# A change to a kernel

A Trainium2 kernel in Tile. Each change is traced through the code before it is run; then its result is given, and at the end why.

## The inputs

From the reference program:

~~~python
D_MODEL = 1024
BATCH = 1
SEQ = 1024
DEPTH = 1
CONV_WIDTH = 512
CONV_K = 3
N_HEADS = 8
HEAD_DIM = 64
ATTN_WIDTH = N_HEADS * HEAD_DIM
Q_BLOCK = 128
N_GROUPS = 4
EXPERTS_PER_GROUP = 8
N_EXPERTS = N_GROUPS * EXPERTS_PER_GROUP
TOP_K_IN_GROUP = 2
D_EXPERT = 256
EPS = 1e-6
IN_COLS = 3 * CONV_WIDTH + 3 * ATTN_WIDTH + N_HEADS + 2 * D_MODEL
kernel_name = "hybrid_shortconv_fox_hmoe_block"
_drawn_inputs = setup_inputs
def setup_inputs(seed: int = 0) -> dict:
    key = jax.random.key(seed)
    ks = jax.random.split(key, 22)
    f32 = jnp.float32
    L = DEPTH
    def nrm(k, shape, scale):
        return jax.random.normal(k, shape, f32) * scale
    return {
        "x": nrm(ks[0], (BATCH, SEQ, D_MODEL), 1.0),
        "c": nrm(ks[1], (BATCH, D_MODEL), 1.0),
        "w_ada": nrm(ks[2], (L, D_MODEL, 6 * D_MODEL), 0.5 * D_MODEL ** -0.5),
        "b_ada": nrm(ks[3], (L, 6 * D_MODEL), 0.02),
        "norm1_w": 1.0 + nrm(ks[4], (L, D_MODEL), 0.02),
        "w_in": nrm(ks[5], (L, D_MODEL, IN_COLS), D_MODEL ** -0.5),
        "b_forget": 4.0 + nrm(ks[6], (L, N_HEADS), 0.5),
        "conv_w": nrm(ks[7], (L, CONV_K, CONV_WIDTH), CONV_K ** -0.5),
        "q_norm_w": 1.0 + nrm(ks[8], (L, HEAD_DIM), 0.02),
        "k_norm_w": 1.0 + nrm(ks[9], (L, HEAD_DIM), 0.02),
        "w_out_conv": nrm(ks[10], (L, CONV_WIDTH, D_MODEL), CONV_WIDTH ** -0.5),
        "w_out_attn": nrm(ks[11], (L, ATTN_WIDTH, D_MODEL), ATTN_WIDTH ** -0.5),
        "w_o": nrm(ks[12], (L, D_MODEL, D_MODEL), D_MODEL ** -0.5),
        "norm2_w": 1.0 + nrm(ks[13], (L, D_MODEL), 0.02),
        "w_router_group": nrm(ks[14], (L, D_MODEL, N_GROUPS), D_MODEL ** -0.5),
        "b_router_group": nrm(ks[15], (L, N_GROUPS), 0.01),
        "w_router_expert": nrm(ks[16], (L, D_MODEL, N_EXPERTS), D_MODEL ** -0.5),
        "b_router_expert": nrm(ks[17], (L, N_EXPERTS), 0.01),
        "w_gate": nrm(ks[18], (L, N_EXPERTS, D_MODEL, D_EXPERT), D_MODEL ** -0.5),
        "w_up": nrm(ks[19], (L, N_EXPERTS, D_MODEL, D_EXPERT), D_MODEL ** -0.5),
        "w_down": nrm(ks[20], (L, N_EXPERTS, D_EXPERT, D_MODEL), D_EXPERT ** -0.5),
    }
def setup_inputs(seed=0):
    import zlib
    import numpy as np
    out = dict(_drawn_inputs(seed))
    spreads = {}
    factors = {'norm1_w': 5.763,
     'b_forget': 43.936,
     'q_norm_w': 64.0,
     'k_norm_w': 64.0,
     'norm2_w': 28.457,
     'b_router_group': 200.0,
     'b_router_expert': 64.0}
    for name, (base, spread) in spreads.items():
        noise = np.random.default_rng([zlib.crc32(name.encode()), seed]).standard_normal(out[name].shape)
        drawn = base * np.exp(spread * noise) if base else spread * noise
        out[name] = __import__('jax').numpy.asarray(drawn.astype(out[name].dtype))
    for name, factor in factors.items():
        out[name] = (out[name] * factor).astype(out[name].dtype)
    return out
~~~

## The kernel

This version passes the check below. Parts that the changes do not touch are left out, as marked.

~~~python
from contextlib import ExitStack, contextmanager
import numpy as np
import concourse.bacc as bacc
import concourse.bass as bass
import concourse.tile as tile
from concourse import mybir
from concourse.bass import ds
from concourse.bass_utils import run_bass_kernel_spmd
from concourse.masks import make_identity
F32 = mybir.dt.float32
F32R = mybir.dt.float32r
BF16 = mybir.dt.bfloat16
# ... lines 13 to 17 left out
PSUM = bass.MemoryType.PSUM
DRAM = bass.MemoryType.DRAM
P = 128
D = 1024
S = 1024
KC = D // P
TB = S // P
NH = 8
DH = 64
NE = 32
# ... lines 28 to 43 left out
def plan_room():
    fill = [t for t, n in RAW_ROOM for _ in range(n)]
    ring = [t for t in fill if t not in SPLIT_ROOM]
    free = [(0.0, t) for t, n in SPLIT_ROOM.items() if t not in fill for _ in range(n)]
    pairs, split, done = [], 0.0, 10.0
    for i in range(NCHUNK):
        if piece_of(i) in WHOLE:
            done += 4 / 3
            if i < len(fill) and fill[i] in SPLIT_ROOM:
                free.append((done, fill[i]))
            continue
        got = []
        for _ in range(2):
            got.append(min(free))
            free.remove(got[-1])
        split = max(split, got[-1][0]) + 1
        done = max(done + 1, split + 2 / 3)
        if i < len(fill) and fill[i] in SPLIT_ROOM:
            free.append((split, fill[i]))
        for _, t in got:
            free.append((done, t))
            pairs.append(t)
    return fill, ring, pairs
class Builder:
    def __init__(self, tc, a, out):
        self.tc, self.nc, self.a, self.out = tc, tc.nc, a, out
    def split(self, shape, src, lo_eng=None):
        nc = self.nc
        pool, tag, bufs = self.rawp
        raw = pool.tile(shape, F32, name=tag, tag=tag, bufs=bufs)
        nc.sync.dma_start(out=raw, in_=src)
        hi = self.wp.tile(shape, F32R, name="wphi", tag="wphi", bufs=4)
        lo = self.wp.tile(shape, F32R, name="wplo", tag="wplo", bufs=4)
        nc.scalar.activation(hi, raw, AF.Copy)
        (lo_eng or nc.vector).tensor_tensor(out=lo, in0=raw, in1=hi.bitcast(F32), op=ALU.subtract)
        return hi, lo
# ... lines 80 to 92 left out
    def build(self):
        tc, nc = self.tc, self.nc
        with ExitStack() as ctx:
            self.const = ctx.enter_context(tc.tile_pool(name="const", bufs=1))
            self.dram = ctx.enter_context(tc.tile_pool(name="scr", bufs=1, space=DRAM))
            self.setup()
            self.hp = tc.alloc_tile_pool(name="hp", bufs=4, side="left", reuse_waits="tile")
            self.hT = []
            for th in range(2):
                hi = self.hp.tile([P, KC, 512], F32R, name=f"hhi{th}", tag="H")
                lo = self.hp.tile([P, KC, 512], F32R, name=f"hlo{th}", tag="H")
                self.hT.append((hi, lo))
# ... lines 105 to 112 left out
    def setup(self):
        nc, c, a = self.nc, self.const, self.a
        self.ident = c.tile([P, P], F32, name="ident")
        make_identity(nc, self.ident)
# ... lines 117 to 130 left out
        nc.vector.tensor_copy(self.identb, self.ident)
# ... lines 132 to 151 left out
        self.d_f = d.tile([NH, S], F32, name="d_f")
# ... lines 153 to 161 left out
    def silu_c(self, pool):
# ... lines 163 to 166 left out
        nc.scalar.activation(sg, cb, AF.Sigmoid)
# ... lines 168 to 170 left out
    def load_wa(self, which, idx):
        n = self.a[which].shape[-1]
        return [self.split([P, 2, n], self.a[which][idx, k2]) for k2 in range(4)]
    def start(self):
        tc, nc, a = self.tc, self.nc, self.a
        self.wp = tc.alloc_tile_pool(name="wp", bufs=4, side="right", reuse_waits="tile")
        self.sgp = tc.alloc_tile_pool(name="sgp", bufs=1, side="right", reuse_waits="tile")
        self.stage_tile = self.sgp.tile([P, 4 * (S + 2)], F32, name="stage", tag="pa0")
        self.qvp = tc.alloc_tile_pool(name="qvp", bufs=1, side="right", reuse_waits="tile")
        self.rawp = (self.qvp, "waraw", 1)
        with tc.tile_pool(name="st", bufs=1, side="left", reuse_waits="tile") as sp, \
                tc.tile_pool(name="stps", bufs=8, space=PSUM, reuse_waits="tile") as pp:
# ... lines 183 to 190 left out
            xs, ada, ws, accs = [], {}, [], []
            def load_x(n):
                for tb in range(len(xs), len(xs) + n):
                    src = a["x"][tb * P:(tb + 1) * P, :]
                    if tb < 4:
                        xs.append(self.stage(tb, D))
                        nc.sync.dma_start(out=xs[tb], in_=src)
                    else:
                        xs.append(ld(src))
            rs = []
            def factors(pair):
# ... lines 202 to 205 left out
                rs.append(self.rstd(sp, ss, 2, 1.0 / D, f"x{pair}"))
            def norm(pair):
                r = rs[pair]
                for b in range(2):
# ... lines 210 to 212 left out
                    for q in range(2):
                        ps = pp.tile([P, 512], F32, name="stp", tag="stp")
                        for j in range(4):
                            nc.tensor.transpose(ps[:, j * P:(j + 1) * P],
                                                x[:, (4 * q + j) * P:(4 * q + j + 1) * P], self.ident)
                        dst = xnT[:, 4 * q:4 * q + 4, tb * P:(tb + 1) * P]
                        src = ps.rearrange("p (j t) -> p j t", j=4)
                        if q == 0:
                            nc.scalar.activation(dst, src, AF.Copy)
# ... lines 222 to 224 left out
            def load_w(kc):
                ada[kc] = [ld(a["w_ada"][blk]) for blk in (8 + kc, kc)]
                if kc % 2 == 0:
                    ws.append(self.split([P, 2, 392], a["w_q0"][0, kc // 2],
                                         lo_eng=nc.vector if kc < 2 else nc.gpsimd))
            def modulation(kc):
                for wt, blk in zip(ada[kc], (8 + kc, kc)):
# ... lines 232 to 234 left out
            def first(kc, th):
                hi, lo = self.hT[th]
                h = xnT[:, kc, th * 512:(th + 1) * 512]
                nc.scalar.activation(h, h, AF.Identity, scale=g1[:, kc:kc + 1], bias=self.mod[:, kc:kc + 1])
                nc.scalar.activation(hi[:, kc, :], h, AF.Copy)
                eng = nc.vector if th else nc.gpsimd
                eng.tensor_tensor(out=lo[:, kc, :], in0=h, in1=hi[:, kc, :].bitcast(F32), op=ALU.subtract)
                w = ws[kc // 2]
                for tb in range(4 * th, 4 * th + 4):
                    if kc == 0:
                        accs.append(pp.tile([P, 512], F32, name="stp", tag="stp"))
                    self.mm3(accs[tb][:, 0:392], tb, kc, w[0][:, kc % 2, :], w[1][:, kc % 2, :])
            for step in START.split():
# ... lines 248 to 251 left out
            self.z = self.qvp.tile([P, TB, NH], F32, name="z")
# ... lines 253 to 258 left out
    def mm3(self, ps, tb, kc, wh, wl):
        nc = self.nc
        hi, lo = self.hT[tb // 4]
        sl = slice((tb % 4) * P, (tb % 4 + 1) * P)
        nc.tensor.matmul(ps, hi[:, kc, sl], wh, start=(kc == 0), stop=False)
        nc.tensor.matmul(ps, hi[:, kc, sl], wl, start=False, stop=False)
        nc.tensor.matmul(ps, lo[:, kc, sl], wh, start=False, stop=(kc == KC - 1))
# ... lines 266 to 269 left out
    def qkv_evac(self, tb, ps):
        nc = self.nc
        nc.scalar.activation(self.qk[tb // 4][:, tb % 4, :], ps[:, 0:256], AF.Copy)
        vp = ps[:, 256:384].rearrange("p (h d) -> p h d", h=2)
        nc.scalar.activation(self.v[:, tb, :, 0:DH], vp, AF.Copy)
        nc.vector.tensor_tensor(out=self.v[:, tb, :, DH:P], in0=vp, in1=self.v[:, tb, :, 0:DH].bitcast(F32),
                                op=ALU.subtract)
    def forget(self):
        nc, ap = self.nc, self.atp
        n = NH * TB
        z = self.z.rearrange("p t h -> p (t h)")
        buf = ap.tile([P, S], F32, name="fgt", tag="p7")
        t = {k: buf[:, i * n:(i + 1) * n] for i, k in enumerate(("a", "e", "s", "t", "p", "lf", "tot", "f"))}
# ... lines 283 to 295 left out
        ps = self.aps.tile([P, 512], F32, name="fps", tag="T", bufs=2)
        nc.tensor.matmul(ps[:, 0:n], self.tri, t["lf"], start=True, stop=True)
        nc.tensor.matmul(ps[:, n:2 * n], self.ones, t["lf"], start=True, stop=True)
        tot = t["tot"].rearrange("p (t h) -> p t h", h=NH)
        nc.vector.memset(tot[:, 0, :], 0.0)
        for tb in range(1, TB):
            nc.vector.tensor_tensor(out=tot[:, tb, :], in0=ps[:, n + NH * tb - NH:n + NH * tb], in1=tot[:, tb - 1, :],
                                    op=ALU.add)
        nc.vector.tensor_tensor(out=t["f"], in0=ps[:, 0:n], in1=t["tot"], op=ALU.add)
        pt = self.aps.tile([P, 512], F32, name="fpt", tag="T", bufs=2)
        nc.tensor.transpose(pt[0:n, 0:P], t["f"], self.ident)
        fr = ap.tile([n, P], F32, name="fgr", tag="y")
        nc.scalar.activation(fr, pt[0:n, 0:P], AF.Copy)
        for tb in range(TB):
            nc.sync.dma_start(out=self.d_f[:, tb * P:(tb + 1) * P], in_=fr[tb * NH:(tb + 1) * NH, :])
# ... lines 311 to 314 left out
    def qk_begin(self):
        ap = self.atp
        self.q1 = [ap.tile([P, S], F32R, name="q1", tag="q1", bufs=3) for _ in range(2)]
        self.k12 = [ap.tile([P, 2, S], F32R, name="k12", tag="k12", bufs=3) for _ in range(2)]
    def qk_finish(self, th):
        nc, ap, q1, k12 = self.nc, self.atp, self.q1, self.k12
        st = self.qk[th]
        sq = self.stage(2 + th, S).rearrange("p (t c) -> p t c", t=4)
        nc.gpsimd.tensor_tensor(out=sq, in0=st, in1=st, op=ALU.mult)
        ss = ap.tile([P, 16], F32, name="ssq", tag="ssq", bufs=2)
        nc.vector.tensor_reduce(ss, sq.rearrange("p t (g d) -> p (t g) d", d=DH), axis=AX.X, op=ALU.add)
        r = self.rstd(ap, ss, 16, 1.0 / DH, "qk")
        sv = st.rearrange("p t (g d) -> p (t g) d", d=DH)
        nc.vector.tensor_tensor(out=sv, in0=sv, in1=r.unsqueeze(2).to_broadcast([P, 16, DH]), op=ALU.mult)
        cs = slice(th * 512, (th + 1) * 512)
        for which, wv in ((0, self.wq), (1, self.wk)):
            ps = self.aps.tile([P, 512], F32, name="qkT", tag="T", bufs=2)
            for t in range(4):
                nc.tensor.transpose(ps[:, t * P:(t + 1) * P], st[:, t, which * P:(which + 1) * P], self.ident)
            for j in range(2):
                own = slice(j * DH, (j + 1) * DH)
                oth = slice((1 - j) * DH, (2 - j) * DH)
                if which == 0:
                    hi, lo = q1[j][own, cs], q1[j][oth, cs]
                else:
                    hi, lo = k12[j][own, 0, cs], k12[j][own, 1, cs]
                nc.scalar.activation(hi, ps[own, :], AF.Copy, scale=wv[own, :])
                nc.vector.scalar_tensor_tensor(lo, ps[own, :], wv[own, :], hi.bitcast(F32),
                                               op0=ALU.mult, op1=ALU.subtract)
        for j in range(2):
# ... lines 345 to 350 stand in the diff
        for g in range(2):
            prob = []
            for i in range(4 * g, 4 * g + 4):
                n = (i + 1) * P
                m = ap.tile([P, 2], F32, name="m", tag="m", bufs=4)
                su = ap.tile([P, 1], F32, name="su", tag="su", bufs=4)
                pr = ap.tile([P, n], F32, name=f"p{i}", tag=f"p{i}", bufs=1)
                for b, c0 in enumerate(range(0, n, 512)):
                    w = min(512, n - c0)
                    sps = pp.tile([P, 512], F32, name="sps", tag="S", bufs=3)
                    diag = c0 + 512 >= n
                    wm = max(256, w)
                    for part in range(2):
                        nc.tensor.matmul(sps[:, 0:wm], q1[:, i * P:(i + 1) * P], k12[:, part, c0:c0 + wm],
                                         start=(part == 0), stop=(part == 1 and not diag))
                    if diag:
                        nc.tensor.matmul(sps[:, w - P:w], self.identb, self.maskb, start=False, stop=True)
                    nc.vector.tensor_tensor_reduce(out=pr[:, c0:c0 + w], in0=sps[:, 0:w], in1=fk[:, c0:c0 + w],
                                                   scale=1.0, scalar=m[:, 0:1] if b else 3.0e38, op0=ALU.add,
                                                   op1=ALU.min, accum_out=m[:, b:b + 1])
                nc.scalar.activation(pr, pr, AF.Exp, bias=m[:, b:b + 1], scale=-1.0, accum_out=su)
# ... lines 372 to 393 stand in the diff
            eng = nc.gpsimd if h == NH - 1 else nc.sync
# ... lines 395 to 400 stand in the diff
            if hp > 0:
                w = self.load_wa("w_qkv", hp - 1)
                self.qkv_begin()
                self.qk_begin()
                for tb in range(TB):
                    ps = self.aps.tile([P, 512], F32, name="qkvp", tag="A", bufs=2)
                    for kc in range(KC):
                        wh, wl = w[kc // 2]
                        self.mm3(ps[:, 0:384], tb, kc, wh[:, kc % 2, :], wl[:, kc % 2, :])
                    self.qkv_evac(tb, ps)
                    if tb % 4 == 3:
                        self.qk_finish(tb // 4)
            else:
                self.qk_begin()
                self.forget()
                for th in range(2):
                    self.qk_finish(th)
            self.conv(hp)
# ... lines 419 to 426 stand in the diff
    def projT(self, ps, th, w):
        nc = self.nc
        hi, lo = self.hT[th]
        for kc in range(KC):
            wh, wl = w(kc)
            nc.tensor.matmul(ps, wh, hi[:, kc, :], start=(kc == 0), stop=False)
            nc.tensor.matmul(ps, wh, lo[:, kc, :], start=False, stop=False)
            nc.tensor.matmul(ps, wl, hi[:, kc, :], start=False, stop=(kc == KC - 1))
    def conv(self, cc):
        nc = self.nc
        w = self.load_wa("w_conv", cc)
        u, r = self.stage(2, S + 2), self.stage(3, S)
        nc.vector.memset(u[:, 0:2], 0.0)
        for m in range(3):
            for th in range(2):
                ps = self.aps.tile([P, 512], F32, name="cps", tag="A", bufs=2)
                self.projT(ps, th, lambda kc: tuple(x[:, kc % 2, m * P:(m + 1) * P] for x in w[kc // 2]))
                us = u[:, 2 + th * 512:2 + (th + 1) * 512]
                if m == 0:
                    nc.scalar.activation(us, ps, AF.Copy)
                elif m == 1:
                    nc.vector.tensor_tensor(out=us, in0=ps, in1=us, op=ALU.mult)
                else:
                    rs = r[:, th * 512:(th + 1) * 512]
                    nc.vector.tensor_tensor(out=rs, in0=ps, in1=rs, op=ALU.mult)
                    nc.sync.dma_start(out=self.d_ya[cc * P:(cc + 1) * P, th * 512:(th + 1) * 512], in_=rs)
            if m == 1:
                nc.scalar.activation(r, u[:, 0:S], AF.Copy, scale=self.cw[:, cc, 0:1])
# ... lines 455 to 457 left out
    def load_y(self, src, th, hi, lo, pool, tag, bufs):
        nc = self.nc
        sv = src.rearrange("(k p) t -> p k t", p=P)
        for k in (0, 2):
            raw = pool.tile([P, 2, 512], F32, name="yraw", tag=tag, bufs=bufs)
            nc.sync.dma_start(out=raw, in_=sv[:, k:k + 2, th * 512:(th + 1) * 512])
            nc.scalar.activation(hi[:, k:k + 2, :], raw, AF.Copy)
            nc.vector.tensor_tensor(out=lo[:, k:k + 2, :], in0=raw, in1=hi[:, k:k + 2, :].bitcast(F32),
                                    op=ALU.subtract)
        return hi, lo
    def proj_y(self, ps, y, wt, c0):
        nc = self.nc
        for k in range(4):
            wh, wl = (x[:, k, c0:c0 + P] for x in wt)
            nc.tensor.matmul(ps, wh, y[0][:, k, :], start=(k == 0), stop=False)
            nc.tensor.matmul(ps, wh, y[1][:, k, :], start=False, stop=False)
            nc.tensor.matmul(ps, wl, y[0][:, k, :], start=False, stop=(k == 3))
    def conv_out(self):
        nc, a = self.nc, self.a
        self.pa0 = self.stage_tile[:, 0:KC * 512].rearrange("p (k t) -> p k t", k=KC)
        hi = self.qvp.tile([P, 4, 512], F32R, name="yhi", tag="v", bufs=2)
        lo = self.atp.tile([P, 4, 512], F32R, name="ylo", tag="k12", bufs=3)
        y = self.load_y(self.d_ya, 0, hi, lo, self.wp, "wplo", 4)
        for dc in range(KC):
            wt = self.split([P, 4, P], a["w_oc"][dc // 2][:, :, dc % 2 * P:(dc % 2 + 1) * P])
            ps = self.aps.tile([P, 512], F32, name="ops", tag="A", bufs=2)
            self.proj_y(ps, y, wt, 0)
# ... lines 485 to 498 stand in the diff
        mg = tc.alloc_tile_pool(name="mg", bufs=1, side="right", reuse_waits="tile")
        self.mgp = mg
        row = [mg.tile([P, D], F32, name="row", tag="row", bufs=2) for _ in range(2)]
        pa = [self.pa0, mg.tile([P, KC, 512], F32, name="pa1", tag="pa1")]
        self.rawp = (mg, "wpraw", 3)
        self.opp = tc.alloc_tile_pool(name="opp", bufs=4, space=PSUM, side="right", reuse_waits="tile")
        pp = tc.alloc_tile_pool(name="cps", bufs=2, space=PSUM, reuse_waits="tile")
        def load_y(src, th, pool, tag, bufs):
            parts = [cp.tile([P, 4, 512], F32R, name=n, tag=n, bufs=2) for n in ("yhi", "ylo")]
            return self.load_y(src, th, *parts, pool, tag, bufs)
        def conv_out(dp):
            wt = self.split([P, 4, 256], a["w_oc"][dp])
            for sub in range(2):
                ps = pp.tile([P, 512], F32, name="paps", tag="paps")
                self.proj_y(ps, ya, wt, sub * P)
                nc.scalar.activation(pa[1][:, 2 * dp + sub, :], ps, AF.Copy)
        self.cb2 = cp.tile([P, D], F32, name="cb2")
        nc.sync.dma_start(out=self.cb2, in_=self.d_c.to_broadcast([P, D]))
        self.gate1 = cp.tile([P, D], F32, name="gate1")
        wo = []
        for th in range(2):
            wt = None
            if th == 1:
                half = self.begin_wo(0)
            for dc in range(KC):
                gates = self.gates0 if (th, dc) == (0, 0) else []
                for gi in range(0 if gates else 2):
                    w = self.split([P, KC, P], a["w_g"][dc, gi])
                    ps = pp.tile([P, 512], F32, name="gps", tag="gps")
                    self.projT(ps, th, lambda kc: (w[0][:, kc, :], w[1][:, kc, :]))
                    sg = cp.tile([P, 512], F32, name="sg", tag="sg", bufs=4)
                    nc.scalar.activation(sg, ps, AF.Sigmoid)
                    gates.append(sg)
# ... lines 532 to 534 left out
                if dc % 2 == 0:
                    wt = self.split([P, 4, 256], a["w_oa"][dc // 2])
                ps = pp.tile([P, 512], F32, name="paps", tag="paps")
# ... lines 538 to 544 left out
                if th == 0 and 1 <= dc <= 4:
                    conv_out(dc - 1)
                if (th, dc) == (0, 6):
                    yb.append(load_y(self.d_yb, 1, mg, "wpraw", 3))
                n0 = 16 + 2 * (8 * th + dc)
                self.ada2(cp, pp, row, n0, n0 + 2)
                if th == 1 and dc % 2 == 1:
                    wo.append(self.load_wo(half, 0, len(wo)))
# ... lines 553 to 555 left out
        pp.release()
        self.out_proj(pa, row, wo)
        self.opp.release()
    def begin_wo(self, half):
        return [self.hp.tile([P, 4, D], F32R, name=f"wo{part}{half}", tag="H") for part in ("hi", "lo")]
    def load_wo(self, parts, half, k):
        nc = self.nc
        hi, lo = (t[:, k, :] for t in parts)
        pool, tag, bufs = (self.mgp, "wpraw", 3) if k < 3 else (self.wp, "wphi", 4)
# ... lines 565 to 567 left out
        nc.scalar.activation(hi, raw, AF.Copy)
        nc.vector.tensor_tensor(out=lo, in0=raw, in1=hi.bitcast(F32), op=ALU.subtract)
        return hi, lo
    def ada2(self, cp, pp, row, n0, n1):
        nc, a = self.nc, self.a
        for blk in range(n0, n1):
# ... lines 574 to 582 left out
            pt = pp.tile([KC, P], F32, name="rowps", tag="paps")
            nc.tensor.transpose(pt, m, self.ident)
# ... lines 585 to 590 left out
    def out_proj(self, pa, row, wo):
        tc, nc, a = self.tc, self.nc, self.a
        shift2, g2 = row
        with ExitStack() as ctx:
            dp = ctx.enter_context(tc.tile_pool(name="dp", bufs=2, side="right", reuse_waits="tile"))
            pp = ctx.enter_context(tc.tile_pool(name="dps", bufs=2, space=PSUM, reuse_waits="tile"))
            self.out_init = []
            def prepare(tb):
# ... lines 599 to 601 left out
                nc.scalar.activation(mh, src, AF.Copy)
                nc.vector.tensor_tensor(out=ml, in0=src, in1=mh.bitcast(F32), op=ALU.subtract)
# ... lines 604 to 606 left out
            def product(o, lhs, which, kc, cs, start=False, stop=False):
                return nc.tensor.matmul(o[cs.start][:, 0:cs.stop - cs.start], lhs[:, kc, :], wo[kc][which][:, cs],
                                        start=start, stop=stop)
            def low(mh, ml, o, cols=halves):
                for cs in cols:
                    o[cs.start] = self.opp.tile([P, 512], F32, name="ops")
                for kc in range(KC):
                    for cs in cols:
                        done = product(o, mh, 1, kc, cs, start=(kc == 0))
                return done
            def high(mh, ml, o, cols=halves, parts=(0, 1)):
                for lhs in [(mh, ml)[i] for i in parts]:
                    for kc in range(KC):
                        for cs in cols:
                            done = product(o, lhs, 0, kc, cs, stop=(lhs is ml and kc == KC - 1))
# ... lines 622 to 626 left out
            def transposed(x, cs, b, xTh, xTl):
                ps = pp.tile([P, 512], F32, name="xT")
                ks = range(cs.start // P, cs.stop // P)
                for j, kc in enumerate(ks):
                    turned = nc.tensor.transpose(ps[:, j * P:(j + 1) * P], x[:, kc * P:(kc + 1) * P], self.ident)
                pv = ps[:, 0:len(ks) * P].rearrange("p (j t) -> p j t", j=len(ks))
                dh, dl = (t[:, ks[0]:ks[-1] + 1, b * P:(b + 1) * P] for t in (xTh, xTl))
                copied = nc.scalar.activation(dh, pv, AF.Copy)
                low = nc.vector.tensor_tensor(out=dl, in0=pv, in1=dh.bitcast(F32), op=ALU.subtract)
                return copied, turned, low
            def logits(rps, cs, b, xTh, xTl):
                for kc in range(cs.start // P, cs.stop // P):
                    for w, t in enumerate((xTh, xTl)):
# ... lines 640 to 643 left out
            def last_pair(before):
                xTh = dp.tile([P, KC, 256], F32R, name="xTh", bufs=1)
                xTl = dp.tile([P, KC, 256], F32R, name="xTl", bufs=1)
                rps = pp.tile([P, 512], F32, name="rps", tag="rps")
                rs, xs, ms, sums = [], [], [], []
                def begin(b):
                    x = dp.tile([P, D], F32, name="xr")
                    self.x_last = nc.sync.dma_start(out=x, in_=a["x"][(6 + b) * P:(7 + b) * P, :])
                    xs.append(x)
                    ms.append(prepare(6 + b))
                    sums.append(dp.tile([P, 3], F32, name="ss3"))
# ... lines 655 to 657 left out
                def turned(b, cs):
                    with self.in_order() as order:
                        copied, last, low = transposed(xs[b], cs, b, xTh, xTl)
                        order(last)
                    return copied, low
                def routed(b, cs):
                    with self.in_order() as order:
                        order(logits(rps, cs, b, xTh, xTl))
                def scale(b, n):
                    x, ss = xs[b], sums[b]
                    self.out_init.append(nc.scalar.dma_start(out=self.out[(6 + b) * P:(7 + b) * P, :], in_=x))
                    for i in range(1, n):
                        nc.vector.tensor_tensor(out=ss[:, 0:1], in0=ss[:, 0:1], in1=ss[:, i:i + 1], op=ALU.add)
                    rs.append(self.rstd(dp, ss[:, 0:1], 1, 1.0 / D, f"d{b}"))
# ... lines 672 to 676 left out
                with self.in_order() as order:
                    order(low(*ms[1], ends[:2]))
                for q, cs in enumerate(halves):
                    added(0, q, cs)
                    behind, _ = turned(0, cs)
                    with self.in_order() as order:
                        order(high(*ms[1], ends[:1], (q,)))
                scale(0, 2)
                added(1, 0, ends[0])
                with self.in_order() as order:
                    order(high(*ms[1], ends[1:2]))
                with self.in_order() as order, tc.issue_after(behind.ins):
                    order(next(before))
# ... lines 690 to 692 left out
                _, split = turned(1, ends[0])
                added(1, 1, ends[1])
                with tc.issue_after(split.ins):
# ... lines 696 to 702 left out
                own = self.route(dp, pp, 3, None, None, rs, rps)
                next(own)
                with self.in_order() as order:
                    low(*ms[1], ends[2:])
                    order(high(*ms[1], ends[2:]))
                turned(1, ends[1])
                added(1, 2, ends[2])
                copied, split = turned(1, ends[2])
                scale(1, 3)
                with tc.issue_after(split.ins):
# ... lines 713 to 715 left out
                with self.in_order() as order, tc.issue_after(behind.ins):
                    order(next(before))
                    done = next(before)
                    self.route_weights(self.choice_weights(*done[0:1], *done[2:7])[0], *done)
                dead = self.opp.tile([P, 512], F32, name="ops")
                with self.in_order() as order:
                    order(self.warm(dead, 22))
                choice = next(own)
                zeroed = self.zero_rows(copied)
                with tc.issue_after(zeroed.ins):
                    val, last = self.choice_weights(*choice)
                with tc.issue_after(stored.ins):
                    self.raw_fill("H0")
                with tc.issue_after(self.chosen.ins):
                    nc.vector.scalar_tensor_tensor(u, u, rs[1], shift2, op0=ALU.mult, op1=ALU.add)
                stored = nc.sync.dma_start(out=self.d_h2[7 * P:8 * P, :], in_=u)
                with self.in_order() as order, tc.issue_after(last.ins):
                    order(next(own))
                with self.in_order() as order:
                    order(self.warm(dead, 5))
                self.raw_rest(stored)
                with self.in_order() as order, tc.issue_after(last.ins), tc.issue_after(zeroed.ins):
                    order(next(own))
                with self.in_order() as order:
                    order(self.warm(dead, 10))
                return val, done, next(own)
            for pair in range(3):
                rs, rps = [], None
                if pair == 2:
                    rps = pp.tile([P, 512], F32, name="rps", tag="rps")
                if pair == 0:
                    self.route_consts(dp)
                for b in range(2):
# ... lines 749 to 757 left out
                    self.out_init.append(nc.scalar.dma_start(out=self.out[tb * P:(tb + 1) * P, :], in_=x))
                    if tb == 0:
                        self.route_setup(dp, pp)
# ... lines 761 to 763 left out
                    for cs in halves:
                        copied = transposed(x, cs, b, xTh, xTl)[0]
                        if rps is not None:
                            logits(rps, cs, b, xTh, xTl)
                    ss = dp.tile([P, 2], F32, name="ss2")
                    with tc.issue_after(copied.ins):
                        for q, cs in enumerate(halves):
# ... lines 771 to 773 left out
                    rs.append(r)
# ... lines 775 to 779 left out
                steps = self.route(dp, pp, pair, xTh, xTl, rs, rps)
# ... lines 781 to 785 left out
            self.gather_rows(0, CAP, self.tabi[:, self.order[0]:self.order[0] + 1])
            with tc.issue_after(self.table_last.ins):
# ... lines 788 to 817 left out
    def route_setup(self, dp, pp):
# ... lines 819 to 823 left out
        for kc in range(1, KC):
            nc.vector.scalar_tensor_tensor(cc, wr[:, kc, :], self.mod[:, 24 + kc:25 + kc], cc,
                                           op0=ALU.mult, op1=ALU.add)
        ps = pp.tile([P, 512], F32, name="rps0", tag="rps")
# ... lines 828 to 833 left out
        nc.scalar.activation(self.wrc[:, :, 0:36], wr, AF.Copy)
        nc.vector.tensor_tensor(out=self.wrc[:, :, 36:72], in0=wr, in1=self.wrc[:, :, 0:36].bitcast(F32),
                                op=ALU.subtract)
    def after(self, ins, others, reason):
        for o in others:
            self.tc.add_manual_dep(ins.ins, o.ins.name, mybir.DependencyInfo(mybir.DependencyClass.Sync,
                                                                            mybir.DependencyReason.DATA), reason=reason)
    @contextmanager
    def in_order(self):
        def order(ins):
            self.pe_last = ins
        with self.tc.issue_after(self.pe_last.ins):
            yield order
    def warm(self, ps, n):
        w = self.wrc.rearrange("p k c -> p (k c)")
        for _ in range(n):
            last = self.nc.tensor.matmul(ps[:, 0:512], w[:, 0:P], w[:, 0:512], start=True, stop=True)
        return last
    def unordered(self, ins, others, befores, reason):
        for o in others:
            self.tc.declare_no_dep(ins.ins, o.ins, reason=reason)
        self.after(ins, befores, reason)
        return ins
    def route(self, dp, pp, g, xTh, xTl, rs, ps=None):
        nc = self.nc
        nb, nt, tbs = 2, 2 * P, (2 * g, 2 * g + 1)
        def T(shape, name, dt=F32):
            t = name if name == "twts" else f"{name}{g // 3}"
            return dp.tile(shape, dt, name=t, tag=t, bufs=1)
        L = T([P, 2, 36], "L")
        if ps is None:
            ps = pp.tile([P, 512], F32, name="rps", tag="rps")
            for kc in range(KC):
                for w, x in enumerate((xTh, xTl)):
# ... lines 868 to 870 left out
            nc.scalar.activation(lt, ps[0:72, 0:nt], AF.Copy)
            for b in range(nb):
                nc.tensor.transpose(ps[:, 256 + b * 72:328 + b * 72], lt[:, b * P:(b + 1) * P], self.ident[0:72, 0:72])
        ps2 = ps[:, 256:400]
        for b in range(nb):
            if g == 3 and b == 1:
                yield None
# ... lines 878 to 881 left out
        def first_max(v, n, rev, nm):
            m = T([P, 2], f"{nm}m")
            nc.vector.tensor_reduce(m, v, axis=AX.X, op=ALU.max)
            e = T([P, 2, n], f"{nm}e")
            nc.vector.tensor_tensor(out=e, in0=v, in1=m.unsqueeze(2).to_broadcast([P, nb, n]), op=ALU.is_equal)
            nc.vector.tensor_tensor(out=e, in0=e, in1=rev.unsqueeze(1).to_broadcast([P, nb, n]), op=ALU.mult)
            r = T([P, 2], f"{nm}r")
# ... lines 889 to 891 left out
        gm, og, _ = first_max(lg, 4, self.rev[:, NE - 4:NE], "fg")
        nc.vector.tensor_scalar(og, og, -1.0, 1e30, op0=ALU.add, op1=ALU.mult)
        lm = T([P, 2, NE], "lm")
# ... lines 895 to 901 left out
        oh = T([P, 2, NE], "oh", BF16)
        self.chosen = nc.vector.tensor_tensor(out=oh, in0=o1, in1=o2, op=ALU.add)
        if g == 3:
            yield g, T, lg, gm, m1, m2
# ... lines 906 to 915 left out
        yield ranked
# ... lines 917 to 919 left out
        ids = T([P, 2, 2, 2, NE], "tids", BF16)
        for k, o in enumerate((o1, o2)):
            for b in range(nb):
                for i in range(2):
                    self.tids_last = nc.scalar.activation(ids[:, k, b, i, :], o[:, b, :], AF.Copy, scale=self.val[:, tbs[b], i:i + 1])
        rk = T([P, 2, 2], "rk")
        ro = T([P, 2, 2, NE], "ro")
        lhs = T([P, 2, 2, P], "tlhs", BF16)
        for k, o in enumerate((o1, o2)):
# ... lines 929 to 939 left out
        acc = self.tacc
        self.tabi_last = nc.vector.tensor_tensor(out=self.tabi if g == 3 else acc[:, 0, :], in0=acc[:, 0, :], in1=pt,
                                                 op=ALU.subtract)
        if g == 3:
            with self.tc.issue_after(self.tabi_last.ins):
                count()
        yield self.table_last
        yield g, ps, T, lg, gm, m1, m2, o1, o2, r1, r2, rk, lhs
    def choice_weights(self, g, T, lg, gm, m1, m2):
        nc, nb = self.nc, 2
        ex = T([P, 2, 4], "ex")
        nc.gpsimd.tensor_tensor(out=ex, in0=lg, in1=gm.unsqueeze(2).to_broadcast([P, nb, 4]), op=ALU.subtract)
        nc.scalar.activation(ex, ex, AF.Exp)
        psel = T([P, 2], "psel")
        nc.vector.tensor_reduce(psel, ex, axis=AX.X, op=ALU.add)
        nc.vector.reciprocal(psel, psel)
        _, rec = self.recq[g]
        wt = rec.bitcast(F32)
        e2 = T([P, 2], "e2")
        nc.gpsimd.tensor_tensor(out=e2, in0=m2, in1=m1, op=ALU.subtract)
        self.exp_last = nc.scalar.activation(e2, e2, AF.Exp)
        den = T([P, 2], "den")
        nc.gpsimd.tensor_scalar(den, e2, 1.0, None, op0=ALU.add)
        last = nc.vector.reciprocal(den, den)
# ... lines 964 to 968 left out
        val = T([P, 2, 2, 3], "tval", BF16)
        tm = T([P, 2, 2], "tm")
        w = wt[:, :, :, 1]
        nc.gpsimd.tensor_copy(val[:, :, :, 0], w)
        nc.gpsimd.tensor_tensor(out=tm, in0=w, in1=val[:, :, :, 0], op=ALU.subtract)
        nc.gpsimd.tensor_copy(val[:, :, :, 1], tm)
        nc.gpsimd.tensor_tensor(out=val[:, :, :, 2], in0=tm, in1=val[:, :, :, 1], op=ALU.subtract)
        return val, last
    def route_weights(self, val, g, ps, T, lg, gm, m1, m2, o1, o2, r1, r2, rk, lhs):
        nc, nb, acc = self.nc, 2, self.tacc
        kb = [(k, b) for k in range(2) for b in range(nb)]
        pw = ps[:, 0:32]
        wts = T([P, 2, 2, 3, NE], "twts", BF16)
        for k, b in kb:
            o = (o1, o2)[k]
            with ExitStack() as behind:
                if g == 3:
                    behind.enter_context(self.tc.issue_after(self.gather.ins))
# ... lines 987 to 993 left out
        nc.vector.tensor_tensor(out=self.tabw if g == 3 else acc[:, 1, :], in0=acc[:, 1, :], in1=pw, op=ALU.add)
    def route_index(self, g, ps, T, lg, gm, m1, m2, o1, o2, r1, r2, rk, lhs):
        nc = self.nc
        idx, _ = self.recq[g]
        with self.tc.issue_after(self.tabi_last.ins):
            ee = T([P, 2, 2], "ee")
            for k, r in enumerate((r1, r2)):
                nc.vector.tensor_scalar(ee[:, k, :], r, -1.0, float(NE + (P - 1) * NCOL), op0=ALU.mult, op1=ALU.add)
            ri, ei, ra = (T([P, 2, 2], n, I32) for n in ("ri", "ei", "ra"))
# ... lines 1003 to 1011 left out
    def scatter(self, g, k):
# ... lines 1013 to 1015 left out
        for b in range(2):
            ins = nc.gpsimd.indirect_dma_start(
                out=tab, out_offset=bass.IndirectOffsetOnAxis(ap=idx[:, k, b:b + 1].bitcast(U32), axis=0),
                in_=rec[:, k, b, :], in_offset=None)
            self.recs.append(self.unordered(ins, self.recs, self.tab_init, "no two records share a row"))
    def route_finish(self, dp, pp):
        nc = self.nc
        ps = pp.tile([P, 256], F32, name="cntp", tag="aT")
        nc.tensor.matmul(ps[:, 0:NE], self.onesb, self.csum, start=True, stop=True)
        def T(shape, name, dt=F32):
            return dp.tile(shape, dt, name=name, tag=name, bufs=1)
        ci, nf, inc = T([P, NE], "ci", I32), T([P, NE], "nf"), T([P, NE], "inc")
# ... lines 1028 to 1031 left out
        zero = T([P, NE], "zero")
        nc.vector.memset(zero, 0.0)
        nc.vector.tensor_tensor_scan(inc, nf, zero, 0.0, op0=ALU.add, op1=ALU.add)
        j = T([P, 1], "jidx")
        nc.gpsimd.iota(j, pattern=[[0, 1]], base=0, channel_multiplier=1, allow_small_or_imprecise_dtypes=True)
        cmp = T([P, NE], "cmp")
        nc.vector.tensor_scalar(cmp, inc, j, None, op0=ALU.is_le)
        code = T([P, 2], "code")
        nc.vector.tensor_reduce(code[:, 0:1], cmp, axis=AX.X, op=ALU.add)
        nc.vector.tensor_tensor(out=cmp, in0=cmp, in1=inc, op=ALU.mult)
        bs = T([P, 1], "bs")
        nc.vector.tensor_reduce(bs, cmp, axis=AX.X, op=ALU.max)
        nc.vector.tensor_tensor(out=bs, in0=j, in1=bs, op=ALU.subtract)
# ... lines 1045 to 1051 left out
    def raw_begin(self):
        a = self.a
        self.order = [8 * g + e for e in range(8) for g in range(4)]
        gu = [[a["w_gu"][e, q] for q in range(2)] for e in self.order] + [[]]
        wd = [[]] + [[a["w_d"][e]] for e in self.order]
        self.twos = [p for g, w in zip(gu, wd) for p in g + w]
# ... lines 1058 to 1063 left out
    def raw_rest(self, stored):
        with self.tc.issue_after(stored.ins):
            self.raw_fill("H1")
            self.raw_fill("H2", "H3", "wpraw")
    def zero_rows(self, late):
# ... lines 1069 to 1071 left out
        with self.tc.issue_after(late.ins):
            for t in self.xg:
                zeroed = self.nc.scalar.activation(t.rearrange("p (a b) -> p a b", a=KC), self.ones.unsqueeze(1)
                                                   .to_broadcast([P, KC, P]), AF.Copy, scale=0.0)
        return zeroed
    def raw_next(self, limit):
# ... lines 1078 to 1088 left out
        else:
            self.raws.append(self.raw_load(self.half(src, i % 2)))
# ... lines 1091 to 1120 left out
    def moe(self):
        tc, nc, a = self.tc, self.nc, self.a
        with ExitStack() as ctx:
            mp = ctx.enter_context(tc.tile_pool(name="mp", bufs=2, side="left", reuse_waits="tile"))
            pp = ctx.enter_context(tc.tile_pool(name="mps", bufs=2, space=PSUM, reuse_waits="tile"))
            self.mp, self.pp = mp, pp
            self.wk = tc.alloc_tile_pool(name="wk", bufs=2, side="left", reuse_waits="tile")
# ... lines 1128 to 1133 left out
            with tc.issue_after(ld.ins):
# ... lines 1135 to 1137 left out
            xs = self.tokens(0, CAP, self.tabi[:, self.order[0]:self.order[0] + 1])
            jobs, acts = [], None
            for n, e in enumerate(self.order):
                if n in SCATTERS:
                    with tc.issue_after(self.gather.ins):
                        for g, k in SCATTERS[n]:
                            self.scatter(g, k)
                if n == 14:
                    self.route_finish(mp, pp)
# ... lines 1147 to 1153 left out
                def between():
                    if n < NE - 1:
                        f = self.order[n + 1]
                        following.append(self.tokens(n + 1, CAP, self.tabi[:, f:f + 1]))
# ... lines 1158 to 1160 left out
                jobs.append([xs[0]])
# ... lines 1162 to 1164 left out
            self.wk = ctx.enter_context(tc.tile_pool(name="wko", bufs=1, side="left", reuse_waits="tile"))
# ... lines 1166 to 1180 left out
    def whole(self, src):
        return self.raws.pop(0) if src is None else self.raw_load(src)
    def piece_done(self, src):
        i = self.npiece
        self.npiece += 1
        if src is None and self.slot_of(i) in self.ring:
# ... lines 1187 to 1189 left out
    def piece(self, src):
# ... lines 1191 to 1194 left out
        hi, lo = (self.piece_tile(t, list(raw.shape), F32R) for t in self.pairs[2 * i:2 * i + 2] or ("mhi", "row"))
        with ExitStack() as late:
            if i < 6:
                late.enter_context(self.tc.issue_after(self.tabi_last.ins))
                late.enter_context(self.tc.issue_after(self.tids_last.ins))
            nc.scalar.activation(hi, raw, AF.Copy)
            nc.vector.tensor_tensor(out=lo, in0=raw, in1=hi.bitcast(F32), op=ALU.subtract)
        self.piece_done(src)
        return hi, lo
# ... lines 1204 to 1212 left out
    def tokens(self, n, m, idx):
        nc, wk, pp = self.nc, self.wk, self.pp
# ... lines 1215 to 1219 left out
        ps = pp.tile([P, KC, P], F32, name="xT", tag="xT", bufs=1)
        with self.in_turn(n) as turn:
            for kc in range(KC):
                turn(nc.tensor.transpose(ps[:, kc, 0:m], x[0:m, kc * P:(kc + 1) * P], self.ident[0:m, 0:m]))
        nc.scalar.activation(xf, ps[:, 0:nw, 0:m], AF.Copy)
        nc.scalar.activation(xh, ps[:, nw:KC, 0:m], AF.Copy)
        nc.vector.tensor_tensor(out=xl, in0=ps[:, nw:KC, 0:m], in1=xh.bitcast(F32), op=ALU.subtract)
        return idx, nw, xf, xh, xl
    @contextmanager
    def in_turn(self, n):
        def turn(ins):
            self.turn = ins if n < NE else None
        with ExitStack() as ctx:
            if n < NE and self.turn is not None:
                ctx.enter_context(self.tc.issue_after(self.turn.ins))
            yield turn
    def front(self, n, m, nw, xf, xh, xl, comb, wgu_src, before=None, between=None):
        nc, wk, pp = self.nc, self.wk, self.pp
        gu = pp.tile([P, 512], F32, name="gu", tag="gu")[0:m, :]
        for q in range(4):
# ... lines 1240 to 1250 left out
            with self.in_turn(n) as turn:
                for kc in ks:
                    wh, wl = (t[:, kc % 2, :] for t in w)
                    nc.tensor.matmul(gu, xh[:, kc - nw, :], wh, start=(kc == 0), stop=False)
                    nc.tensor.matmul(gu, xh[:, kc - nw, :], wl, start=False, stop=False)
                    turn(nc.tensor.matmul(gu, xl[:, kc - nw, :], wh, start=False, stop=(kc == KC - 1)))
# ... lines 1257 to 1262 left out
    def turned(self, n, m, s):
        nc, wk, pp = self.nc, self.wk, self.pp
        ps = pp.tile([P, 256], F32, name="aT", tag="aT")
        with self.in_turn(n) as turn:
            for j in range(2):
                turn(nc.tensor.transpose(ps[:, j * P:j * P + m], s[:, j * P:(j + 1) * P], self.ident[0:m, 0:m]))
# ... lines 1269 to 1271 left out
        nc.scalar.activation(ah, pv, AF.Copy)
        nc.vector.tensor_tensor(out=al, in0=pv, in1=ah.bitcast(F32), op=ALU.subtract)
        return ah, al
    def back(self, n, m, idx, ah, al, wd_src):
        nc, wk, pp = self.nc, self.wk, self.pp
        wd = [self.piece(wd_src[q]) for q in range(2)]
        y = wk.tile([P, D], F32, name="y", bufs=2 if n < NE else 1)[0:m, :]
        yp = pp.tile([P, D], F32, name="yp", tag="yp", bufs=1)[0:m, :]
        with self.in_turn(n) as turn:
            for nn in range(2):
                cs = slice(nn * 512, (nn + 1) * 512)
                for j in range(2):
                    wh, wl = wd[j]
                    nc.tensor.matmul(yp[:, cs], ah[:, j, :], wh[:, cs], start=(j == 0), stop=False)
                    nc.tensor.matmul(yp[:, cs], ah[:, j, :], wl[:, cs], start=False, stop=False)
                    turn(nc.tensor.matmul(yp[:, cs], al[:, j, :], wh[:, cs], start=False, stop=(j == 1)))
        nc.vector.tensor_tensor(out=y, in0=yp, in1=self.gate2[0:m, :], op=ALU.mult)
        ins = nc.gpsimd.indirect_dma_start(out=self.out, out_offset=bass.IndirectOffsetOnAxis(ap=idx, axis=0),
# ... lines 1290 to 1348 left out
~~~

## The check

Each version is built for the chip and then run in the instruction-level simulator with its race detector on. The run must end, and the outputs must be finite and agree with the reference within bounds. A version can fail by a data race, a semaphore race, a deadlock, NaN or inf, wrong values, a read of memory that it has not written, or a refusal by the build. The simulator fills memory that was never written with NaN and refuses most reads of bytes that still belong to an earlier tile. Tile gives a tile its slot at its first write; tiles of one tag take their slots in the order in which the code first writes them, while other ready work may be reordered; a deadlock over slots is found when the kernel is built.

## Change 1, to the kernel above

~~~diff
--- before.py
+++ after.py
@@ -345,6 +345,20 @@
             own = slice(j * DH, (j + 1) * DH)
             oth = slice((1 - j) * DH, (2 - j) * DH)
             nc.sync.dma_start(out=k12[j][oth, :, cs].bitcast(F32), in_=k12[j][own, :, cs].bitcast(F32))
+    @contextmanager
+    def beside(self, others, n=0):
+        work = [w for _, w in zip(range(n), others)]
+        if self.filling is None:
+            yield lambda ins: None
+            return
+        def order(ins):
+            self.filling = ins
+        with ExitStack() as ctx:
+            if self.filling:
+                ctx.enter_context(self.tc.issue_after(self.filling.ins))
+            for w in work:
+                order(w())
+            yield order
     def head(self, h, q1, k12, v, fk):
         nc, ap, pp = self.nc, self.atp, self.aps
         j2 = h % 2
@@ -372,22 +386,35 @@
                 nc.vector.reciprocal(su, su)
                 nc.gpsimd.tensor_scalar(pr, pr, su, 1.0, op0=ALU.mult, op1=ALU.mult)
                 prob.append(pr)
+            others = iter(())
+            if (h, g) == (NH - 1, 1):
+                self.conv_out()
+                others = self.first_gates()
             acc = pp.tile([P, 512], F32, name="pv", tag="PV", bufs=1)
             last = 4 * g + 3
-            for j in range(last + 1):
-                i0 = max(4 * g, j)
-                off = (i0 - 4 * g) * P
-                tp = pp.tile([P, 512], F32, name="pT", tag="T", bufs=2)
-                for i in range(i0, last + 1):
-                    o = (i - 4 * g) * P
-                    nc.tensor.transpose(tp[:, o:o + P], prob[i - 4 * g][:, j * P:(j + 1) * P], self.ident)
-                ph = ap.tile([P, 512], F32R, name="ph", tag="ph", bufs=2)
-                pl = ap.tile([P, 512], F32R, name="pl", tag="pl", bufs=2)
-                nc.scalar.activation(ph[:, off:], tp[:, off:], AF.Copy)
-                nc.vector.tensor_tensor(out=pl[:, off:], in0=tp[:, off:], in1=ph[:, off:].bitcast(F32),
-                                        op=ALU.subtract)
-                nc.tensor.matmul(acc[:, off:], v[:, j, j2, :], ph[:, off:], start=(j == 0), stop=False)
-                nc.tensor.matmul(acc[:, off:], v[:, j, j2, :], pl[:, off:], start=False, stop=(j == last))
+            parts = []
+            for j in range(last + 2):
+                if j <= last:
+                    i0 = max(4 * g, j)
+                    off = (i0 - 4 * g) * P
+                    tp = pp.tile([P, 512], F32, name="pT", tag="T", bufs=2)
+                    with self.beside(others) as order:
+                        for i in range(i0, last + 1):
+                            o = (i - 4 * g) * P
+                            order(nc.tensor.transpose(tp[:, o:o + P], prob[i - 4 * g][:, j * P:(j + 1) * P],
+                                                      self.ident))
+                    ph = ap.tile([P, 512], F32R, name="ph", tag="ph", bufs=2)
+                    pl = ap.tile([P, 512], F32R, name="pl", tag="pl", bufs=2)
+                    nc.scalar.activation(ph[:, off:], tp[:, off:], AF.Copy)
+                    nc.vector.tensor_tensor(out=pl[:, off:], in0=tp[:, off:], in1=ph[:, off:].bitcast(F32),
+                                            op=ALU.subtract)
+                    parts.append((off, ph, pl))
+                if j > 0:
+                    with self.beside(others, 6) as order:
+                        off, *ps = parts[j - 1]
+                        for n, p in enumerate(ps):
+                            order(nc.tensor.matmul(acc[:, off:], v[:, j - 1, j2, :], p[:, off:],
+                                                   start=(j == 1 and n == 0), stop=(j == last + 1 and n == 1)))
             y = ap.tile([DH, 512], F32, name="y", tag="y", bufs=1)
             nc.scalar.activation(y, acc[DH:P, :], AF.Copy)
             nc.vector.tensor_tensor(out=y, in0=acc[0:DH, :], in1=y, op=ALU.add)
@@ -395,6 +422,7 @@
             eng.dma_start(out=self.d_yb[h * DH:(h + 1) * DH, g * 512:(g + 1) * 512], in_=y)
     def attention(self):
         tc = self.tc
+        self.filling = None
         self.atp = tc.alloc_tile_pool(name="attn", bufs=1, side="left", reuse_waits="tile")
         self.aps = tc.alloc_tile_pool(name="aps", bufs=1, space=PSUM, reuse_waits="tile")
         for hp in range(4):
@@ -419,8 +447,6 @@
             q1, k12, v = self.q1, self.k12, self.v
             for j in range(2):
                 self.head(2 * hp + j, q1[j], k12[j], v, self.keyrow(2 * hp + j))
-        self.conv_out()
-        self.first_gates()
         self.atp.release()
         self.qvp.release()
         self.aps.release()
@@ -485,14 +511,26 @@
             nc.scalar.activation(self.pa0[:, dc, :], ps, AF.Copy)
     def first_gates(self):
         nc = self.nc
+        self.filling = False
         both = self.wp.tile([P, 2, 512], F32, name="sg0", tag="wplo", bufs=4)
         self.rawp = (self.wp, "wplo", 4)
-        for gi in range(2):
-            w = self.split([P, KC, P], self.a["w_g"][0, gi])
-            ps = self.aps.tile([P, 512], F32, name="ops", tag="A", bufs=2)
-            self.projT(ps, 0, lambda kc: (w[0][:, kc, :], w[1][:, kc, :]))
-            nc.scalar.activation(both[:, gi, :], ps, AF.Sigmoid)
         self.gates0 = [both[:, gi, :] for gi in range(2)]
+        ws = [self.split([P, KC, P], self.a["w_g"][0, gi]) for gi in range(2)]
+        hi, lo = self.hT[0]
+        def product(ps, gi, kc, n):
+            wh, wl = ws[gi][0][:, kc, :], ws[gi][1][:, kc, :]
+            ins = nc.tensor.matmul(ps, wl if n == 2 else wh, lo[:, kc, :] if n == 1 else hi[:, kc, :],
+                                   start=(kc == 0 and n == 0), stop=(kc == KC - 1 and n == 2))
+            if kc == KC - 1 and n == 2:
+                nc.scalar.activation(self.gates0[gi], ps, AF.Sigmoid)
+            return ins
+        def products():
+            for gi in range(2):
+                ps = self.aps.tile([P, 512], F32, name="ops", tag="A", bufs=2)
+                for kc in range(KC):
+                    for n in range(3):
+                        yield lambda at=(ps, gi, kc, n): product(*at)
+        return products()
     def mid(self):
         tc, nc, a = self.tc, self.nc, self.a
         cp = tc.alloc_tile_pool(name="cp", bufs=1, side="left", reuse_waits="tile")
~~~

### Trace

Step 1. Inventory.
- Hunk 1 adds `beside(others, n)`. It draws up to n callables, emits them, and puts PE instructions behind `self.filling`.
- Hunk 2, in `head`: at (h, g) = (7, 1) it calls `conv_out` and `first_gates` after the scores and before PV. It also delays the PV matmuls one trip behind the transposes. Tags: `T`, `ph`, `pl`, `PV`, `A`.
- Hunk 3 sets `self.filling = None` in `attention`.
- Hunk 4 drops the two calls after the heads.
- Hunk 5 rewrites `first_gates`: both weight splits come first (`wphi`, `wplo`), and the 48 products become a generator over `A` tiles.

Step 2. Does `beside` lose a work item? `zip(range(n), others)` asks the range first. With n=0 nothing is drawn. With n=6 the range ends before a seventh item is pulled, so the generator keeps it. For h<7 or g=0, `others = iter(())` gives an empty list, and `filling is None` takes the early yield, whose order function accepts any argument. The name exists before the first head because `attention` sets it.

Step 3. Are all gate products emitted? With g=1, last=7 and j runs 0..8. `beside(others, 6)` is entered for j=1..8, which is 8 x 6 = 48. The generator makes 2 x 8 x 3 = 48. Trips j=1..4 carry gi=0 and trips j=5..8 carry gi=1. Item 24 (gi=0, kc=7, n=2) falls in j=4 and emits the sigmoid for gi=0; item 48 falls in j=8 and emits the second. The lambda binds `at=(ps, gi, kc, n)` as a default, so late binding does not corrupt it even though all six are drawn before any is called. The counts match exactly.

Step 4. Arithmetic of a gate. n=0 is wh·hi with start at kc=0; n=1 is wh·lo; n=2 is wl·hi with stop at kc=7. `projT` has the same three terms in the same order. Each `ps` fills its own `A` bank and `acc` sits in the `PV` bank. The Trainium skill's PSUM page limits a first matmul's clearing of bits to its own 2 KiB bank, so an interleaved start in `A` leaves `acc`'s sum intact.

Step 5. PV loop by hand, g=0: last=3, j=0..4.
- j=0: i0=0, off=0, four transposes, ph0/pl0, no matmul.
- j=1: off=128, transposes at 128..511, parts[1]; then parts[0] is unpacked with off=0, and `v[:, 0]` goes with start on n=0 over all 512 columns.
- j=4: no transposes; parts[3], off=384, stop on n=1.

For g=1: j=0..4 give off=0, j=7 gives off=384, and j=8 finishes block 7. `off` is overwritten by the unpack, but the next trip recomputes it before use, and j=last+1 uses only the unpacked value. Inner `n` shadows the score width, which has no later reader here. The local list `ps` does not touch the generator's `ps`. Columns left of `off` in ph are neither written nor read.

Step 6. Can two `ph` slots deadlock with the delay? ph0 and ph1 take both slots. ph2 is written at j=2 and needs PV(0), emitted at j=1. At trip j, ph[j] needs PV(j-2), which is older in code. `pl` is the same. `T` slots are freed by the copy and the subtract of their own trip. No instruction waits for a younger one.

Step 7. Do the added edges make a cycle? `filling` is False after `first_gates`, so the first transpose block gets no edge. The j=0 block leaves the fourth transpose in `filling`; j=1's transposes follow it; the products and PV(0) then follow the last of j=1's. Every edge goes to an already traced PE instruction. Inside one block the products and PV matmuls all point to the old `filling`, not to each other. That loosens only the placement. The true data orders, such as start before accumulate on one tile, come from Tile's dependency tracking. The sigmoid is a ScalarE instruction, so the PE edge does not attach to it.

Step 8. Early `conv_out`: whose bytes does it overwrite? `pa0` is the first 4096 floats of the stage tile, covering nearly all stages. `fk` may live there; where `keyrow` puts it is left out. Its last reader is `in1=fk[:, c0:c0 + w]` in the score loop of g=1, traced before `conv_out`, so the WAR dependency covers it. The PV part reads `prob`, `v`, `ident`, ph and pl, none of them from the stage. `conv(3)` and `qk_finish` are earlier still.

Step 9. Slots taken by `conv_out`. `ylo` is the ninth `k12` tile: hp0 takes 0,1; hp1 2,0; hp2 1,2; hp3 0,1; `ylo` takes 2, whose hp2 owner has finished. Neither live K tile is needed for it. `yhi` uses the second `v` slot while hp3's v holds the other (the allocation lines in `qkv_begin` are left out). That v stays live during PV; `yhi` had the same count of predecessors before, and needs only the slot of hp2's v. Its source `d_ya` was written by every `conv` before these heads.

Step 10. `wplo`, four slots. First-write order is now raw0, lo0, raw1, lo1, then `both`, since `both` is first written by the gi=0 sigmoid. That is five tiles in four slots. raw0 dies once hi0 and lo0 are computed from it, before any product is needed, so `both` takes its slot. lo0 lives to product 24 and lo1 to product 48; neither must be freed for `both`. The four slots before that empty through `conv_out`'s matmuls, which precede. `wphi` needs two of four. Does the sigmoid's wait then close a loop? It waits on gi=0's products and raw0's readers, and by the first-write order it comes after lo1's first write; all of these are older in code.

Step 11. `A`, two slots: the conv_out tiles are evacuated to `pa0`; gi=0 and gi=1 take one each. gi=1's tile is first written in j=5. `PV` and `S` are unaffected. The weight loads on `nc.sync` precede nothing that they wait on: the y stores of h=7 go through gpsimd by `eng`.

Step 12. Removed calls: `atp`, `qvp` and `aps` are released after the heads, and all 48 products and both sigmoids have been traced by then. `gates0` is set before `mid` reads it, and `self.rawp` is reset in `mid`. `first_gates` does not split in `head` again afterwards, as (7,1) is the last pair.

Step 13. Weighing. The riskiest access is the first write of `both` after four other `wplo` tiles. It is closed by the raw0 subtract in `split`, which frees a slot without any gate product. Next is the early write of `pa0`, closed by its position after the score loop. The remaining doubt lies in omitted lines and in the truth test `if self.filling` on an instruction object. The forecast is a pass.

Verdict before the run: it passes the check (chance of passing: 88 in 100).

### Result

The version passed the check. It also gave the right result on a Trainium2 chip.

## Why change 1 passed

A near version read memory that it had not written, or went out of bounds:

~~~text
RuntimeError: Attempt to read data for psum tensor ops_4510 (id: 301) accessed memory that's potentially conflicting with
  - ops_4444 (line 509, 
~~~

From that version to this one:

~~~diff
--- before.py
+++ after.py
@@ -530,5 +530,5 @@
                 for kc in range(KC):
                     for n in range(3):
-                        yield lambda: product(ps, gi, kc, n)
+                        yield lambda at=(ps, gi, kc, n): product(*at)
         return products()
     def mid(self):
~~~

The easiest place to break is the deferred call. `beside` first runs `work = [w for _, w in zip(range(n), others)]`, which pulls six callables, and only then runs `order(w())`. By that time the generator's locals stand at the sixth item. `yield lambda at=(ps, gi, kc, n): product(*at)` freezes each item's own values, so all 48 products are distinct, and the one with `kc == 0 and n == 0` carries `start` for each gate.

The near version's `yield lambda: product(ps, gi, kc, n)` reads the locals at call time (a Python rule). All six calls of a batch then become its last item: n=2 with kc 1, 3, 5 or 7. Eight products would each run six times, and none would carry `start`. By the PSUM page, a matmul without it accumulates or overwrites by bits an earlier user left. The checker treats that first gate matmul as a read of the bank. This fits `Attempt to read data for psum tensor ops_4510`, with `ops_4444` likely an earlier `ops` tile of tag `A`. Both `conv_out` and the gates use that name, and the message is cut off, so the pair is likely, not certain.

The delayed PV matmuls stay sound: `parts` keeps each block's `off`, `ph` and `pl`, and block 0 alone starts `acc`.

The trace in hindsight. The forecast was right. Step 3 decided it: it noticed that all six callables are drawn before any is called and that `at=(ps, gi, kc, n)` binds them, and it counted 8 x 6 = 2 x 8 x 3 = 48. It did not follow what an unbound lambda would do, and step 13 ranked the first write of `both` as riskiest instead. Steps 8 and 9 rested partly on left-out lines (`keyrow`, the `v` allocation). The result settles those for this version, along with the doubt about the truth test `if self.filling`.

To carry over. When a change collects callables from a generator in batches and calls them later, check that each callable binds its own loop values, and that the call carrying `start` for each PSUM tile is really issued.
